# A change to a kernel

A Trainium2 kernel in Tile. Each change is traced through the code before it is run; then its result is given, and at the end why.

## The inputs

From the reference program:

~~~python
D_MODEL = 1024
BATCH = 1
SEQ = 256
DEPTH = 1
GRID_W = 64
CTX_LEN = 256
A_HEADS = 8
A_HEAD_DIM = 64
D_A = A_HEADS * A_HEAD_DIM
LORA_W = 64
LORA_A = 64
LORA_G = 128
B_HEADS = 8
B_HEAD_DIM = 64
D_B = B_HEADS * B_HEAD_DIM
WIN_H = 8
WIN_W = 16
N_EXPERTS = 16
N_GROUPS = 4
EXPERTS_PER_GROUP = N_EXPERTS // N_GROUPS
TOP_K = 2
D_EXPERT = 512
RMS_EPS = 1e-6
GN_EPS = 64e-5
IN_SPLITS = (D_A, D_A, D_A, 2 * LORA_W, 2 * LORA_A, LORA_G, D_B, D_B, D_B, D_MODEL, D_MODEL)
IN_COLS = sum(IN_SPLITS)
IN_OFFSETS = tuple(int(o) for o in np.cumsum(IN_SPLITS)[:-1])
kernel_name = 'hybrid_rwkv7_natten_moe_dit'
_drawn_inputs = setup_inputs
def setup_inputs(seed: int = 0) -> dict:
    key = jax.random.key(seed)
    ks = iter(jax.random.split(key, 40))
    D = D_MODEL
    def nrm(shape, s):
        return jax.random.normal(next(ks), shape, jnp.float32) * s
    inp = {}
    inp['x'] = nrm((BATCH, SEQ, D), 1.0)
    inp['c'] = nrm((BATCH, D), 1.0)
    inp['ctx'] = nrm((BATCH, CTX_LEN, D), 1.0)
    inp['c_ctx'] = nrm((D,), 1.0)
    inp['mod_w'] = nrm((DEPTH, D, 6 * D), 0.5 * D ** -0.5)
    inp['mod_b'] = nrm((DEPTH, 6 * D), 0.02)
    inp['norm1_g'] = 1.0 + nrm((DEPTH, D), 0.05)
    inp['norm2_g'] = 1.0 + nrm((DEPTH, D), 0.05)
    inp['w_in'] = nrm((DEPTH, D, IN_COLS), D ** -0.5)
    inp['rw_w0'] = jax.random.uniform(next(ks), (DEPTH, 2, D_A), jnp.float32, -6.0, 1.0)
    inp['rw_w_lora_b'] = nrm((DEPTH, 2, LORA_W, D_A), 0.5 * LORA_W ** -0.5)
    inp['rw_a0'] = nrm((DEPTH, 2, D_A), 0.5)
    inp['rw_a_lora_b'] = nrm((DEPTH, 2, LORA_A, D_A), 0.5 * LORA_A ** -0.5)
    inp['rw_g_lora_b'] = nrm((DEPTH, LORA_G, D_A), LORA_G ** -0.5)
    inp['rw_k_k'] = 0.85 + nrm((DEPTH, D_A), 0.05)
    inp['rw_k_a'] = 1.0 + nrm((DEPTH, D_A), 0.05)
    inp['rw_r_k'] = nrm((DEPTH, A_HEADS, A_HEAD_DIM), 0.1)
    inp['rw_ln_g'] = 1.0 + nrm((DEPTH, D_A), 0.05)
    inp['rw_ln_b'] = nrm((DEPTH, D_A), 0.02)
    inp['na_q_g'] = 1.0 + nrm((DEPTH, B_HEAD_DIM), 0.1)
    inp['na_k_g'] = 1.0 + nrm((DEPTH, B_HEAD_DIM), 0.1)
    inp['na_rpb'] = nrm((DEPTH, B_HEADS, 2 * WIN_H - 1, 2 * WIN_W - 1), 0.5)
    inp['proj_a'] = nrm((DEPTH, D_A, D), D_A ** -0.5)
    inp['proj_b'] = nrm((DEPTH, D_B, D), D_B ** -0.5)
    inp['w_out'] = nrm((DEPTH, D, D), D ** -0.5)
    inp['router_w'] = nrm((D, N_EXPERTS), D ** -0.5)
    inp['router_bias'] = nrm((N_EXPERTS,), 0.01)
    inp['moe_w1'] = nrm((DEPTH, N_EXPERTS, D, D_EXPERT), D ** -0.5)
    inp['moe_w3'] = nrm((DEPTH, N_EXPERTS, D, D_EXPERT), D ** -0.5)
    inp['moe_w2'] = nrm((DEPTH, N_EXPERTS, D_EXPERT, D), D_EXPERT ** -0.5)
    return inp
def setup_inputs(seed=0):
    import zlib
    import numpy as np
    out = dict(_drawn_inputs(seed))
    spreads = {}
    factors = {'rw_w_lora_b': 5.808,
     'rw_k_k': 8.374,
     'rw_k_a': 3.995,
     'rw_ln_g': 4.252,
     'rw_ln_b': 25.898,
     'na_q_g': 8.0,
     'na_k_g': 8.0,
     'na_rpb': 3.942}
    for name, (base, spread) in spreads.items():
        noise = np.random.default_rng([zlib.crc32(name.encode()), seed]).standard_normal(out[name].shape)
        drawn = base * np.exp(spread * noise) if base else spread * noise
        out[name] = jnp.asarray(drawn.astype(out[name].dtype))
    for name, factor in factors.items():
        out[name] = (out[name] * factor).astype(out[name].dtype)
    return out
~~~

## The kernel

This version passes the check below. Parts that the changes do not touch are left out, as marked.

~~~python
import math
from contextlib import ExitStack
import numpy as np
import concourse.bass as bass
import concourse.tile as tile
from concourse import mybir
from concourse._compat import with_exitstack
F32 = mybir.dt.float32
F32R = mybir.dt.float32r
U32 = mybir.dt.uint32
I32 = mybir.dt.int32
AF = mybir.ActivationFunctionType
ALU = mybir.AluOpType
AX = mybir.AxisListType
PSUM = bass.MemoryType.PSUM
D = 1024
KC = 8
ALPHA = math.exp(-0.5)
NEG = -1.0e30
CAP = 64
GROUPS = {"lw": (1536, 256), "lg": (1792, 128)}
for _i in range(2):
# ... lines 23 to 31 left out
    both = lambda *names: [(n, f) for n in names for f in range(2)]
    mods = [("mod", m, kc) for m in range(3) for kc in range(8)]
    def mix(ws, ms, k):
        out = []
        for w in ws:
            out.append(w)
            for _ in range(k):
                if ms:
                    out.append(ms.pop(0))
        return out + ms
# ... lines 42 to 46 left out
SEQ = _sequence()
ESEQ = [("m5", 0, kc) for kc in range(8)] + [(n, 2 * pr + e, k) for pr in range(8) for n in ("w1", "w3", "w2") for k in range(4) for e in range(2)]
def _constants():
# ... lines 50 to 55 left out
    r = p % 32
    c["selp"] = ((r[:, None] == 0) & (hh[None, :] == 0)) | ((r[:, None] == 16) & (hh[None, :] == 1))
    slot = (p % 64) // 32
    j = p % 32
# ... lines 60 to 75 left out
_CST = _constants()
_LATE = ("tri", "ones", "slots")
_EARLY = ("ident", "selm")
_CST = {n: _CST[n] for n in sorted(_CST, key=lambda n: n not in _EARLY)}
_COFF, NCST = {}, [0, 0]
# ... lines 81 to 84 left out
NEARLY = sum(_CST[_n].shape[1] for _n in _EARLY)
def _cols(v):
    return np.asarray(v).reshape(-1, 128).T
_VECS = [("c", 8), ("cctx", 8), ("n1g", 8), ("mb0", 8), ("mb1", 8), ("mbr", 24), ("n2g", 8), ("w0", 8), ("a0", 8), ("kk", 4), ("ka", 4), ("rk", 4),
         ("lng", 4), ("lnb", 4), ("qg", 1), ("kg", 1)]
_VOFF, _o = {}, 0
for _n, _w in _VECS:
    _VOFF[_n] = (_o, _w)
    _o += _w
NVEC = _o
def _pack(I):
    I = {k: np.asarray(v) for k, v in I.items()}
# ... lines 97 to 99 left out
    parts = dict(c=I["c"][0], cctx=I["c_ctx"], n1g=I["norm1_g"][0], n2g=I["norm2_g"][0], mb0=mb[0], mb1=mb[1], mbr=mb[2:5].reshape(-1), w0=I["rw_w0"][0].reshape(-1),
                 a0=I["rw_a0"][0].reshape(-1), kk=I["rw_k_k"][0], ka=I["rw_k_a"][0], rk=I["rw_r_k"][0].reshape(-1),
                 lng=I["rw_ln_g"][0], lnb=I["rw_ln_b"][0], qg=np.tile(I["na_q_g"][0], 2), kg=np.tile(I["na_k_g"][0], 2))
# ... lines 103 to 133 left out
FILL = [
# ... lines 135 to 139 left out
ORDER = [(("k0", 1), ("k1", 0))] * 3
WARM = {(w, 1, i): n for w, n in (("x", 4), ("y", 3), ("z", 2)) for i in range(3, 8)}
WARM.update({("gn", i): n for i, n in enumerate((4, 4, 10, 3, 5, 5))})
MIX = [7, 1]
DEEP = [3]
class Arena:
    def __init__(self, ap, n):
        self.ap, self.holes, self.peak, self.n = ap, [(0, n)], 0, n
    def get(self, *shape, top=False):
        n = int(np.prod(shape))
        m = -(-n // 8) * 8
        hs = sorted(self.holes, key=lambda h: (h[1] if h[1] < 2 * m else 10 ** 6, -h[0] if top else h[0]))
        for off, size in hs:
            if size >= m:
                self.holes.remove((off, size))
                if top:
                    at = off + size - m
                    if size > m:
                        self.holes.append((off, size - m))
                else:
                    at = off
                    if size > m:
                        self.holes.append((off + m, size - m))
                self.peak = max(self.peak, self.n - sum(s for _, s in self.holes))
                return Buf(self, at, m, n, shape)
        raise MemoryError(f"arena: {m} of {sorted(self.holes)}")
    def put(self, *bufs):
        for b in bufs:
            self.holes.append((b.off, b.size))
        out = []
        for off, size in sorted(self.holes):
            if out and out[-1][0] + out[-1][1] == off:
                out[-1] = (out[-1][0], out[-1][1] + size)
            else:
                out.append((off, size))
        self.holes = out
class Buf:
    def __init__(self, arena, off, size, n, shape):
        self.off, self.size = off, size
        ap = arena.ap[:, off:off + n]
        if len(shape) > 1:
            names = "abcde"[:len(shape)]
            ap = ap.rearrange("p (" + " ".join(names) + ") -> p " + " ".join(names),
                              **{q: s for q, s in zip(names[1:], shape[1:])})
        self.ap = ap
        self.r = ap.bitcast(F32R)
        self.arena = arena
    def parts(self, k):
        return [Buf(self.arena, self.off + i * self.size // k, self.size // k, self.size // k, (self.size // k,)) for i in range(k)]
    def __getitem__(self, i):
        return self.ap[i]
@with_exitstack
def hybrid_kernel(ctx: ExitStack, tc: tile.TileContext, a, out, dbg=None, stop=None):
    nc = tc.nc
    V, S, G, T = nc.vector, nc.scalar, nc.gpsimd, nc.tensor
    dbg = dbg or (lambda n, ap: None)
    NHI, NRAW = 2, 3
    NP, NQ, N2 = 8192 + 1024, 2048 * NHI, 4096
    NF = 52800 - NP - NQ - N2
    sb = ctx.enter_context(tc.tile_pool(name="sb", bufs=1))
    ps = ctx.enter_context(tc.tile_pool(name="ps", bufs=1, space=PSUM))
    def region(name, n, dt, side="left"):
        pool = tc.alloc_tile_pool(name="p_" + name, bufs=1, side=side)
        return pool, Arena(pool.tile([128, n], dt, name=name).bitcast(F32) if dt == F32R else pool.tile([128, n], dt, name=name), n)
    A = Arena(sb.tile([128, NF], F32, name="arena"), NF)
    ppool, P = region("arena_p", NP, F32R, "right")
    qpool, Q = region("arena_q", NQ, F32R)
    pool2, A2 = region("arena_2", N2, F32)
    def pa(name="pa"):
        return ps.tile([128, 512], F32, tag="a", name=name, bufs=4)
    def pb(name="pb"):
        return ps.tile([128, 512], F32, tag="b", name=name, bufs=4)
    own, other = [None], [False]
    ORDERED = mybir.DependencyInfo(mybir.DependencyClass.NoSync, mybir.DependencyReason.DATA)
    def mm(out, lhsT, rhs, start=True, stop=True):
        i = T.matmul(out, lhsT, rhs, start=start, stop=stop, skip_group_check=True)
        if not other[0]:
            own[0] = i.ins
        return i
    def warm(p, site, n=512):
        cb = lambda k, w: cst1[:, _COFF[k][1] - NEARLY:_COFF[k][1] - NEARLY + w // 2].bitcast(mybir.dt.bfloat16)
        before = own[0]
        for _ in range(WARM.get(site, 0)):
            i = T.matmul(p[:, 512 - n:], cb("ob", 128), cb("scanm", n), start=True, stop=True, skip_group_check=True)
            tc.add_manual_dep(i.ins, before.name, ORDERED, reason="not before")
    def split(dhi, dlo, src, eng):
        S.copy(dhi.bitcast(F32R), src)
        eng.tensor_tensor(dlo.bitcast(F32R), src, dhi, op=ALU.subtract)
    def rsqrt(dst, src, mul, add):
        V.tensor_scalar(dst, src, mul, add, op0=ALU.mult, op1=ALU.add)
        S.activation(dst, dst, AF.Sqrt)
        V.reciprocal(dst, dst)
    cst, cst1 = A.get(NEARLY), A.get(NCST[0] - NEARLY)
    vec = A.get(NVEC)
    C = {n: cst[:, o:o + w] if n in _EARLY else cst1[:, o - NEARLY:o - NEARLY + w] for n, (t, o, w) in _COFF.items() if t == 0}
    W = {n: vec[:, o:o + w] for n, (o, w) in _VOFF.items()}
# ... lines 236 to 258 left out
    xT = A.get(8, 512, top=True)
    S.activation(rstd[:, 0:1], sc[:, 0, 0:1], AF.Square)
    S.activation(rstd[:, 0:1], rstd[:, 0:1], AF.Sqrt)
    for st, src in ((1, xt), (0, ct)):
        c = slice(2 * st, 2 * st + 2)
        for i in range(2):
            S.activation(sq.ap, src[:, i, :], AF.Square, accum_out=rstd[:, 2 * st + i:2 * st + i + 1])
        rsqrt(rstd[:, c], rstd[:, c], 1.0 / D, 1e-6)
        for i in range(2):
            V.tensor_scalar(xn[:, 2 * st + i, :], src[:, i, :], rstd[:, 2 * st + i:2 * st + i + 1], None, op0=ALU.mult)
    def turn_x(st, k2):
        p = pb()
        for k in range(2):
            for i in range(2):
                kc = 2 * k2 + k
                T.transpose(p[:, (2 * k + i) * 128:(2 * k + i + 1) * 128], xn[:, 2 * st + i, kc * 128:(kc + 1) * 128], ident)
        (V.tensor_copy if k2 % 2 else S.copy)(xT[:, 2 * k2:2 * k2 + 2, st * 256:st * 256 + 256], p.rearrange("p (k t) -> p k t", k=2))
    mf = A.get(2, 8, 2)
    mrow, mcp = {}, {}
    def mod_rows(q):
        p = mcp.setdefault(0, None) or pb()
        mcp[0] = p
        for kc in range(8):
            g = kc % 4
            mm(p[32 * g:32 * g + 32, :], sc[:, kc, :], mw[q][:, kc, :], start=kc < 4, stop=kc >= 4)
        mrow[q] = A.get(512, top=True)
        S.copy(mrow[q].ap, p)
# ... lines 286 to 298 left out
    def h_split(kc):
        for st, s in ((1, 0), (0, 1)):
            c = slice(st * 256, st * 256 + 256)
            k = dict(scale=mf[:, 1, kc, s:s + 1], bias=mf[:, 0, kc, s:s + 1])
            S.activation(hh.r[:, st, kc, :], xT[:, kc, c], AF.Identity, **k)
            V.tensor_scalar(xT[:, kc, c], xT[:, kc, c], k["scale"], k["bias"], op0=ALU.mult, op1=ALU.add)
        V.tensor_tensor(hl.r[:, :, kc, :], xT[:, kc, :].rearrange("p (s t) -> p s t", s=2), hh[:, :, kc, :], op=ALU.subtract)
    n_loaded, n_used = [0], [0]
    def w_source(n, *k):
        if n == "mod":
            return a["modr"][k[0], k[1]], 256
        if n in ("pa", "pb"):
            return a["pab"][int(n == "pb"), k[0]], 256
        if n == "wo":
            return a["wout"][k[0]], 256
        w = GROUPS[n][1]
        o = _GOFF[n] + 4 * w * k[0]
        return a["win"][:, o:o + 4 * w], w
    def w_load():
        i = n_loaded[0]
        if i < len(SEQ):
            n_loaded[0] += 1
            src, w = w_source(*SEQ[i])
            ld(out=wraw[i % NRAW][:, :4 * w], in_=src)
        for _ in range(2):
            if e_loaded[0] < len(ring):
                e_load()
    ring, half, e_loaded, e_used = [], [], [0], [0]
    def e_load():
        i = e_loaded[0]
        e_loaded[0] += 1
        n, e, k = ESEQ[i]
        src = a["modr"][3, k] if n == "m5" else a[n][e, k]
        bufs = ring[i % len(ring)]
        for j, b in enumerate(bufs):
            ld(out=b.ap, in_=src[:, j * b.size:(j + 1) * b.size])
    def e_unit():
        i = e_used[0]
        e_used[0] += 1
        if i == e_loaded[0]:
            e_load()
        n = 256 if ESEQ[i][0] == "m5" else 512
        return [b[:, c:c + n] for b in ring[i % len(ring)] for c in range(0, b.size, n)]
    def ring_grow(arena, halves=False):
        most = lambda: max([0] + [n for _, n in arena.holes])
        while most() >= 1024:
            ring.append((arena.get(1024),))
        while halves and most() >= 512:
            half.append(arena.get(512))
            if len(half) == 2:
                ring.append(tuple(half))
                half.clear()
    def w_raw(*name):
        i = n_used[0]
        n_used[0] += 1
        assert SEQ[i] == name, (SEQ[i], name)
        return wraw[i % NRAW]
    n_split = [0]
    def w_unit(*name):
        raw = w_raw(*name)
        w = w_source(*name)[1]
        hi, lo = whi[n_split[0] % NHI], wlo[n_split[0] % NHI]
        split(hi[:, :4 * w], lo[:, :4 * w], raw[:, :4 * w], V)
        n_split[0] += 1
        w_load()
        v = lambda t: t.r[:, :4 * w].rearrange("p (k c) -> p k c", c=w)
        return v(hi), v(lo)
    def three(products):
        for i, m in enumerate(products):
            mm(*m)
            if i % 3 == 2 or i == len(products) - 1:
                yield
    def proj_fm(n, nt):
        w = GROUPS[n][1]
        res = [pa()[:, :nt] for _ in range(w // 128)]
        for hf in range(2):
            wh, wl = w_unit(n, hf)
            at = lambda t, k, c: t[:, k, c * 128:(c + 1) * 128]
            hs, us = ([t.r[:, 2 - nt // 256:, 4 * hf + k, :] for k in range(4)] for t in (hh, hl))
            ck = [(c, k) for c in range(len(res)) for k in range(4)]
            yield from three([(res[c], at(wh, k, c), x[k], hf == 0 and k == 0 and x is hs, False) for c, k in ck for x in (hs, us)]
                             + [(res[c], at(wl, k, c), hs[k], False, hf == 1 and k == 3) for c, k in ck])
        return res
    def proj_tm(n):
        res = [pa()[:, :256] for _ in range(4)]
        for hf in range(2):
            wh, wl = w_unit(n, hf)
            at = lambda t, tt, k: t.r[:, tt // 2, 4 * hf + k, tt % 2 * 128:tt % 2 * 128 + 128]
            tk = [(tt, k) for tt in range(4) for k in range(4)]
            yield from three([(res[tt], at(x, tt, k), wh[:, k, :], hf == 0 and k == 0 and x is hh, False) for tt, k in tk for x in (hh, hl)]
                             + [(res[tt], at(hh, tt, k), wl[:, k, :], False, hf == 1 and k == 3) for tt, k in tk])
        return res
    def run(g):
        while True:
            try:
                next(g)
            except StopIteration as e:
                return e.value
    filler = [None]
    fills = iter(FILL)
    def fill():
        for _ in range(next(fills, 0)):
            step()
    def step():
        other[0] = True
        if filler[0] is not None and next(filler[0], "end") == "end":
            filler[0] = None
        other[0] = False
    for _ in range(3):
# ... lines 408 to 410 left out
    FIRST = ("lw", "k0", "k1")
    fout = {n: [(pb if n == "k1" else pa)() for _ in range(2)] for n in FIRST if n != "k1"}
    fw = {}
    def first_split(n, q):
        if q % 2 == 0:
            fw[n] = w_raw(n, q // 2)
        i = n_split[0]
        n_split[0] += 1
        c = slice(512 * (i % 2), 512 * (i % 2) + 512)
        hi, lo = whi[i // 2 % NHI], wlo[i // 2 % NHI]
        split(hi[:, c], lo[:, c], fw[n][:, 512 * (q % 2):512 * (q % 2) + 512], V)
        if q % 2:
            w_load()
        return [t.r[:, c].rearrange("p (k c) -> p k c", k=2) for t in (hi, lo)]
    def first_mm(n, q, c):
        if c == 0:
            fw[n, q] = first_split(n, q)
        wh, wl = fw[n, q]
        for k in range(2):
            kc = 2 * q + k
            ws, ls = wh[:, k, c * 128:(c + 1) * 128], wl[:, k, c * 128:(c + 1) * 128]
            hs, us = (t.r[:, :, kc, :] for t in (hh, hl))
            mm(fout[n][c], ws, hs, start=kc == 0, stop=False)
            mm(fout[n][c], ws, us, start=False, stop=False)
            mm(fout[n][c], ls, hs, start=False, stop=kc == 7)
# ... lines 436 to 478 left out
    kk = [kfk[:, s, 1] for s in range(2)]
    ksq, rn = A.get(4, 512), A.get(512)
    for f in range(2):
        for q, p in enumerate(fout[f"k{f}"]):
            Q = 2 * f + q
            S.copy(kfk[:, :, 0, Q, :], st2(p))
            V.tensor_scalar(kfk[:, :, 1, Q, :], st2(p), W["kk"][:, Q:Q + 1], None, op0=ALU.mult)
            S.activation(ksq[:, Q, :], p, AF.Square, scale=W["kk"][:, Q:Q + 1])
    def k_norm():
        fill()
        p = pb()
        for Q in range(4):
            mm(p[32 * Q:32 * Q + 32, :], C["obc"], ksq[:, Q, :])
        V.tensor_scalar(rn.ap, p, 1e-12, None, op0=ALU.max)
        S.activation(rn.ap, rn.ap, AF.Sqrt)
        V.reciprocal(rn.ap, rn.ap)
    def k_norm2():
        fill()
        pq = [pb() for _ in range(4)]
        for Q in range(4):
            mm(pq[Q], C["selp"][32 * Q:32 * Q + 32, :], rn[32 * Q:32 * Q + 32, :])
        for Q in range(4):
            V.tensor_tensor(kfk[:, :, 1, Q, :], kfk[:, :, 1, Q, :], st2(pq[Q]), op=ALU.mult)
        A.put(ksq, rn)
    m2, m3, m4 = (mcol[:, i, :] for i in range(3))
    def mod_part(p, kc, b):
        for g in range(4):
            mm(p[32 * g:32 * g + 32, 0:256], sc[:, kc, :], b[g], start=kc == 0, stop=kc == 7)
# ... lines 507 to 521 left out
    def mod_gen01(rows):
        for m in range(2):
            yield from mod_gen(m, rows)
    def mixed(g, mods, k):
        n = n_split[0]
        while True:
            try:
                next(g)
            except StopIteration as e:
                return e.value
            if n_split[0] > n:
                n = n_split[0]
                for _ in range(k):
                    next(mods, None)
            yield
# ... lines 537 to 540 left out
    def rw_alloc(s):
        return dict(G=[], NT=A.get(32, 4, 8), BT=[])
    def rw_prep(s, R):
# ... lines 544 to 547 left out
        def low_rank(f):
            for i, (b, src, o) in enumerate(((wlb, lw, 0), (alb, la, 8))):
                p2 = [pb(), pb()]
                for q in range(2):
                    for d in range(2):
                        r_ = slice(64 * d, 64 * d + 64)
                        Q = 2 * f + q
                        mm(p2[d][:, q * 256:(q + 1) * 256], b[r_, Q * 128:(Q + 1) * 128], src[r_, t_])
                fill()
                for d in range(2):
                    for q in range(2):
                        Q = 2 * f + q
                        S.activation(tmps[d][i][:, q * 256:(q + 1) * 256], p2[d][:, q * 256:(q + 1) * 256], AF.Tanh, scale=0.5,
                                     bias=hb[:, o + 4 * d + Q:o + 4 * d + Q + 1])
        def decays(f, d):
            Qs = slice(2 * f, 2 * f + 2)
            sg, aa, cum, bk = tmps[d]
            E = Es[d]
# ... lines 566 to 574 left out
            for q in range(2):
                Q = 2 * f + q
                c = slice(q * 256, (q + 1) * 256)
                S.activation(aa[:, c], aa[:, c], AF.Identity, scale=hb[:, 16 + Q:17 + Q], bias=hb[:, 20 + Q:21 + Q])
            E4 = E.ap.rearrange("p (q c) t -> p q c t", q=2)
            for h in range(2):
# ... lines 581 to 652 left out
        G.memset(bass.AP(tensor=Xi.ap.tensor, offset=Xi.ap.offset, ap=[list(Xi.ap.ap[0]), [33, 32]]), 1.0)
# ... lines 654 to 666 left out
    def rw_chain(s, R):
        pc, GG, NT, BT, vt = (R[n] for n in ("pc", "G", "NT", "BT", "vt"))
        hd = [(h, d) for h in range(2) for d in range(2)]
        for i in range(8):
# ... lines 671 to 683 left out
            px = pb()
            warm(px, ("x", s, i), 256)
            for q in range(4):
                for h, d in hd:
# ... lines 688 to 699 left out
            if not last:
                py = pb()
                warm(py, ("y", s, i))
                for d in range(2):
                    for q in range(4):
# ... lines 705 to 712 left out
            if s:
                fill()
                pz = pb()
                warm(pz, ("z", s, i), 256)
                for q in range(4):
                    for d in range(2):
# ... lines 719 to 729 left out
    RC, RX = [dict(pc=A.get(2, 4, 8), vt=A.get(2, 2, 4, 64)) for _ in range(2)]
    vf = A.get(4, 256)
    tset = lambda: [A.get(512), A.get(512), A.get(512), A.get(16, 2, 32)]
    def values():
# ... lines 734 to 738 left out
        for q2 in range(2):
            p = pb()
            for q in range(2):
                for tt in range(2):
                    for h in range(2):
                        c0 = q * 256 + tt * 128
                        mm(p[64 * h:64 * h + 64, c0:c0 + 128], RX["vt"][:, h, tt, 2 * q2 + q, :], ident)
            S.copy(vf[:, 2 * q2:2 * q2 + 2, :], p.rearrange("p (q t) -> p q t", q=2))
        yield
    AT_ = {}
    def att_proj(g):
        kB, qB, vB, rq = AT_[g] = A.get(2, 512), A.get(2, 256), A.get(4, 256), A.get(2, 4)
        ksq, qsq, rk = A.get(2, 512), A.get(2, 256), A.get(512)
        for q, p in enumerate((yield from proj_fm(f"kB{g}", 512))):
            V.tensor_scalar(kB[:, q, :], p, W["kg"], None, op0=ALU.mult)
            S.activation(ksq[:, q, :], p, AF.Square)
        qs = yield from proj_fm(f"qB{g}", 256)
        p = pa()
# ... lines 757 to 760 left out
        for q, p in enumerate(qs):
            V.tensor_scalar(qB[:, q, :], p, W["qg"], None, op0=ALU.mult)
            S.activation(qsq[:, q, :], p, AF.Square)
        yield
        vs = yield from proj_tm(f"vB{g}")
# ... lines 766 to 772 left out
        V.tensor_scalar(rq.ap, rq.ap, 0.125, None, op0=ALU.mult)
        pq = [pa() for _ in range(2)]
        for q in range(2):
            mm(pq[q], C["selp"][32 * q:32 * q + 32, :], rk[32 * q:32 * q + 32, :])
        for q in range(2):
            V.tensor_tensor(kB[:, q, :], kB[:, q, :], pq[q], op=ALU.mult)
        A.put(qsq, rk)
        yield
    def receptances():
        RX["rf"] = A.get(4, 256)
        for f in range(2):
            for q, p in enumerate((yield from proj_fm(f"r{f}", 256))):
                S.copy(RX["rf"][:, 2 * f + q, :], p)
    lg = A.get(256)
    gA = []
    def ga_alloc():
        if not gA:
            gA.extend(A.get(512) for _ in range(4))
    def gates_a():
        ga_alloc()
        (p,) = yield from proj_fm("lg", 256)
        S.activation(lg.ap, p, AF.Tanh, scale=0.5)
        V.tensor_scalar(lg.ap, lg.ap, 0.5, 0.5, op0=ALU.mult, op1=ALU.add)
        for i in range(4):
            for c, p in enumerate((yield from proj_fm(f"gA{i}", 256))):
                S.activation(gA[i][:, c * 256:(c + 1) * 256], p, AF.Tanh, scale=0.5)
    P.put(hh.parts(2)[0])
    yb = [[P.get(2, 256, top=i == 0) for _ in range(2)] for i in range(2)]
    P.put(hl.parts(2)[0])
    ya = [[P.get(2, 256) for _ in range(2)] for _ in range(2)]
    ATB = {}
    NBI = 4
    def att_core(g):
        kB, qB, vB, rq = AT_[g]
        if g == 0:
            ATB["LG"] = [A.get(512) for _ in range(4)]
            ATB["PT"] = [A.get(4, 256) for _ in range(2)]
            ATB["BI"] = [A.get(6, 64) for _ in range(NBI)]
            ATB["ms"] = A.get(16), A.get(16)
        LG, PT, BI, (mx, sm) = (ATB[n] for n in ("LG", "PT", "BI", "ms"))
        todo = []
        def probs(b, h, L):
            p = pa()
            for kt in range(4):
                T.transpose(p[:, kt * 128:(kt + 1) * 128], L[:, kt * 128:(kt + 1) * 128], ident)
            S.copy(PT[h][:, :, b * 128:(b + 1) * 128], p.rearrange("p (k t) -> p k t", k=4))
        def out_(q):
            po = pa()
            for kt in range(4):
                for h in range(2):
                    c = 64 * (2 * q + h)
                    mm(po[64 * h:64 * h + 64, 0:256], vB[:, kt, c:c + 64], PT[h][:, kt, :], start=kt == 0, stop=kt == 3)
            S.copy(yb[g][0].r[:, q, :], po[:, 0:256])
            V.tensor_tensor(yb[g][1].r[:, q, :], po[:, 0:256], yb[g][0][:, q, :], op=ALU.subtract)
        n = 0
        for q in range(2):
            for h in range(2):
                H_ = 4 * g + 2 * q + h
                bi = BI[H_ % NBI]
                ld(out=bi.ap, in_=a["rpb"][:, H_ * 384:(H_ + 1) * 384].rearrange("p (s k) -> p s k", k=64))
                G.tensor_tensor(bi.ap, bi.ap, C["win"].unsqueeze(1).to_broadcast([128, 6, 64]), op=ALU.add)
            for b in range(2):
                pls = [pa(), pa()]
                for h in range(2):
                    r_ = slice(64 * h, 64 * h + 64)
                    mm(pls[h], qB[r_, q, b * 128:(b + 1) * 128], kB[r_, q, :])
                for h in range(2):
                    pl = pls[h]
                    H_ = 4 * g + 2 * q + h
                    i = 2 * H_ + b
                    L = LG[n % 4]
                    n += 1
                    s0 = 2 - 2 * b
                    rc_ = rq[:, b, 2 * q + h:2 * q + h + 1]
                    V.scalar_tensor_tensor(L[:, 256:512], pl[:, 256:512], rc_, BI[H_ % NBI][:, s0:s0 + 4, :].rearrange("p s k -> p (s k)"),
                                           op0=ALU.mult, op1=ALU.add)
                    S.activation(L[:, 0:256], pl[:, 0:256], AF.Copy, scale=rc_)
                    V.tensor_reduce(mx[:, i:i + 1], L.ap, axis=AX.X, op=ALU.max, negate=True)
                    S.activation(L.ap, L.ap, AF.Exp, bias=mx[:, i:i + 1], accum_out=sm[:, i:i + 1])
                    V.reciprocal(sm[:, i:i + 1], sm[:, i:i + 1])
                    V.tensor_scalar(L.ap, L.ap, sm[:, i:i + 1], None, op0=ALU.mult)
                    todo.append(lambda b=b, h=h, L=L: probs(b, h, L))
                    yield
                if b:
                    todo.append(lambda q=q: out_(q))
                while len(todo) > DEEP[0]:
                    todo.pop(0)()
                    yield
        for f in todo:
            f()
            yield
        A.put(kB, qB, vB, rq)
        if g == 1:
            A.put(*LG, *PT, *BI, mx, sm)
    def proj_y(n, i):
        p = pa()
        ws_, ls_ = w_unit(n, i)
        for c in range(2):
            o = p[:, c * 256:(c + 1) * 256]
            for k in range(4):
                ws, ls = ws_[:, k, c * 128:(c + 1) * 128], ls_[:, k, c * 128:(c + 1) * 128]
                yh, yl = (t.r[:, k % 2, :] for t in (ya if n == "pa" else yb)[k // 2])
                mm(o, ws, yh, start=k == 0, stop=False)
                mm(o, ws, yl, start=False, stop=False)
                mm(o, ls, yh, start=False, stop=k == 3)
            yield
        return p
    tB = []
    def tb_alloc():
        if not tB:
            tB.extend(A.get(512) for _ in range(5))
    def gates_b():
        tb_alloc()
        gt = tB[4]
        for i in range(4):
            for c, p in enumerate((yield from proj_fm(f"gB{i}", 256))):
                S.activation(gt[:, c * 256:(c + 1) * 256], p, AF.Tanh, scale=0.5)
            V.scalar_tensor_tensor(tB[i].ap, gt.ap, 1.0, (yield from proj_y("pb", i)), op0=ALU.add, op1=ALU.mult)
    def both_(a, b, k):
        while a or b:
            for _ in range(k):
                if b and next(b, "end") == "end":
                    b = None
                yield
            if a and next(a, "end") == "end":
                a = None
            yield
    done = set()
    def others():
        yield from values()
        done.add("v")
        yield from att_proj(0)
        yield from both_(att_core(0), att_proj(1), MIX[0])
        yield from receptances()
        done.add("r")
        rows = A.get(256, top=True)
        yield from both_(att_core(1), mod_gen01(rows), MIX[1])
        done.add("att")
        md = mod_gen(2, rows)
        yield from mixed(gates_a(), md, 1)
        yield from md
        done.add("gates")
        A.put(rows)
        yield from gates_b()
    filler[0] = others()
    def until(name):
        while name not in done:
            step()
    k_norm()
    tmps += [tset() for _ in range(2)]
    RC.update(rw_alloc(0))
    rw_prep(0, RC)
    until("v")
    for t in tmps:
        A.put(*t)
    A.put(kparts[0])
    nA, Xi, tmp = A.get(32, 32), A.get(32, 32), A.get(256)
    rw_solve(RC["NT"], nA, Xi, tmp)
    A.put(nA, Xi, tmp)
    zz = [A.get(2, 4, 2, 64) for _ in range(2)]
    for z in zz:
        G.memset(z.ap, 0.0)
    rest = A.get(4, 64), A.get(4, 2, 64)
    rs, sd = rest
    rw_chain(0, RC)
    until("r")
    A.put(*rest)
    A2.put(*RC["BT"])
    A.put(*RC["G"][0], *RC["G"][1], RC["NT"], RC["vt"], RC["pc"])
    t, rf = A.get(4, 256), RX["rf"]
    for Q in range(4):
        V.scalar_tensor_tensor(t[:, Q, :], rf[:, Q, :], W["rk"][:, Q:Q + 1], kf[1][:, Q, :], op0=ALU.mult, op1=ALU.mult)
    for q2 in range(2):
        p = pb()
        mm(p, C["ob"], t[:, 2 * q2:2 * q2 + 2, :].rearrange("p q t -> p (q t)"))
        v2 = vf[:, 2 * q2:2 * q2 + 2, :].rearrange("p q t -> p (q t)")
        V.tensor_tensor(v2, v2, p, op=ALU.mult)
    A.put(t)
    RX.update(rw_alloc(1))
    cum_ = A.get(512)
    tmps[:] = [[A.get(512), A.get(512), cum_, A.get(16, 2, 32)] for _ in range(2)]
    rw_prep(1, RX)
    A.put(cum_, *[t[i] for t in tmps for i in (0, 1, 3)], kparts[1], rf, lw, la, *Es, lora)
    nA, Xi, tmp = A.get(32, 32), A.get(32, 32), A.get(256)
    rest = A.get(4, 64), A.get(4, 2, 64)
    rs, sd = rest
    y = A.get(4, 256)
    ga_alloc()
    tb_alloc()
    ring_grow(A)
    rw_solve(RX["NT"], nA, Xi, tmp)
    A.put(nA, Xi, tmp)
    ring_grow(A)
    rw_chain(1, RX)
    dbg("y", y.ap)
    A2.put(*RX["BT"])
    A.put(*RX["G"][0], *RX["G"][1], RX["NT"], RX["vt"], RX["pc"], *zz, *rest)
    glb, late, x1 = A.get(512), A.get(128 + NCST[1]), A.get(2, D)
    ld(out=x1.ap, in_=a["x"])
    ld(out=glb.ap, in_=a["late"][:, :512])
    ld(out=late.ap, in_=a["late"][:, 512:])
    rwt = late[:, 0:128].rearrange("p (k e) -> p k e", e=16)
    C.update({n: late[:, 128 + o:128 + o + w] for n, (t, o, w) in _COFF.items() if t == 1})
    sq, rn = A.get(4, 256), A.get(256)
    rws, l3, rb = A.get(8, 16), A.get(16), A.get(16)
    ssq, rs2, std, junk = A.get(2, 3), A.get(2), A.get(2), A.get(256)
    tob = A.get(128)
    sco, sel, gate, gstd, one, oneb, s2 = [A.get(2, 16) for _ in range(7)]
    cmp, rank, best, grk, m1 = A.get(8, 4, 4), A.get(8, 4), A.get(2, 4), A.get(2, 4), A.get(2)
    ld(out=rb.ap, in_=a["row"].to_broadcast([128, 16]))
    pos, over = A.get(2, 16), A.get(2)
    ring_grow(A)
    fl = lambda b, i: b[:, 2 * i:2 * i + 2, :].rearrange("p q t -> p (q t)")
    for i in range(2):
        p = pb()
        warm(p, ("gn", i))
        mm(p, C["ob"], fl(y, i))
        V.scalar_tensor_tensor(fl(y, i), p, -1.0 / 64, fl(y, i), op0=ALU.mult, op1=ALU.add)
        S.activation(fl(sq, i), fl(y, i), AF.Square)
    fill()
    p = pb()
    warm(p, ("gn", 2), 256)
    for Q in range(4):
        mm(p[32 * Q:32 * Q + 32, 0:256], C["obc"], sq[:, Q, :])
    rsqrt(rn.ap, p[:, 0:256], 1.0 / 64, 64e-5)
    fill()
    pq = [pb() for _ in range(4)]
    for Q in range(4):
        warm(pq[Q], ("gn", 3), 256)
    for Q in range(4):
        mm(pq[Q][:, 0:256], C["selp"][32 * Q:32 * Q + 32, :], rn[32 * Q:32 * Q + 32, :])
    for Q in range(4):
        V.tensor_tensor(y[:, Q, :], y[:, Q, :], pq[Q][:, 0:256], op=ALU.mult)
        V.tensor_scalar(y[:, Q, :], y[:, Q, :], W["lng"][:, Q:Q + 1], W["lnb"][:, Q:Q + 1], op0=ALU.mult, op1=ALU.add)
    for i in range(2):
        G.tensor_tensor(fl(y, i), fl(y, i), fl(vf, i), op=ALU.add)
        p = pb()
        warm(p, ("gn", 4 + i))
        for q in range(2):
            mm(p[:, q * 256:(q + 1) * 256], glb[:, (2 * i + q) * 128:(2 * i + q + 1) * 128], lg.ap)
        V.tensor_tensor(fl(y, i), fl(y, i), p, op=ALU.mult)
        yh, yl = ya[i]
        S.copy(yh.r.rearrange("p q t -> p (q t)"), fl(y, i))
        V.tensor_tensor(yl.r.rearrange("p q t -> p (q t)"), fl(y, i), yh.ap.rearrange("p q t -> p (q t)"), op=ALU.subtract)
    dbg("ya", y.ap)
    while filler[0] is not None:
        step()
    pool2.release()
    pool2, A2 = region("arena_g", N2, F32R)
    mgh, mgl = A2.get(8, 256), A2.get(8, 256)
    for i in range(4):
        V.scalar_tensor_tensor(gA[i].ap, gA[i].ap, 1.0, run(proj_y("pa", i)), op0=ALU.add, op1=ALU.mult)
        V.tensor_tensor(gA[i].ap, gA[i].ap, tB[i].ap, op=ALU.add)
        mh = mgh[:, 2 * i:2 * i + 2, :].rearrange("p c t -> p (c t)")
        ml = mgl[:, 2 * i:2 * i + 2, :].rearrange("p c t -> p (c t)")
        S.activation(mh.bitcast(F32R), gA[i].ap, AF.Copy, scale=0.5)
        V.scalar_tensor_tensor(ml.bitcast(F32R), gA[i].ap, 0.5, mh, op0=ALU.mult, op1=ALU.subtract)
    A.put(*gA, *tB, lg, sq, rn, y, vf, cst1, glb)
    ppool.release()
    ppool, P = region("arena_p", NP, F32, "right")
    xT, m5r, mb5, junk5 = P.get(8, 256), P.get(D), P.get(256), P.get(256)
    ld(out=mb5.ap, in_=a["mb5"])
    gsl = [A.get(1) for _ in range(2)]
    ring_grow(P)
    ring_grow(A, True)
    dbg("mgh", mgh.ap), dbg("mgl", mgl.ap)
    G.tensor_tensor(rws.ap, rwt, m4.unsqueeze(2).to_broadcast([128, 8, 16]), op=ALU.mult)
    def side():
        for tt in range(2):
            for k4 in range(2):
                p = pb()
                for k in range(4):
                    T.transpose(p[:, k * 128:(k + 1) * 128], x1[:, tt, (4 * k4 + k) * 128:(4 * k4 + k + 1) * 128], ident)
                (S.copy if k4 else V.tensor_copy)(xT[:, 4 * k4:4 * k4 + 4, tt * 128:(tt + 1) * 128], p.rearrange("p (k t) -> p k t", k=4))
        p = pb()
        for kc in range(8):
            mm(p[0:1, 0:16], m3[:, kc:kc + 1], rwt[:, kc, :], start=kc == 0, stop=kc == 7)
        V.tensor_copy(l3[0:1, :], p[0:1, 0:16])
        p = pb()
        mm(p[:, 0:16], C["ones"][0:1, :], l3[0:1, :])
        V.tensor_copy(l3.ap, p[:, 0:16])
    BF = mybir.dt.bfloat16
    trib, onesb = (tob.ap.bitcast(BF)[:, 128 * i:128 * i + 128] for i in range(2))
    oneb = oneb.ap.rearrange("p t e -> p (t e)").bitcast(BF)[:, 0:32].rearrange("p (t e) -> p t e", t=2)
    V.tensor_copy(trib, C["tri"])
    V.tensor_copy(onesb, C["ones"])
    G.memset(cmp.ap, 0.0)
    plg, pss = [pb(), pb()], pb()
    for n4 in range(4):
        pp = [pa()[:, :256] for _ in range(2)]
        for hf in range(2):
            wh, wl = w_unit("wo", 2 * n4 + hf)
            for c, o in enumerate(pp):
                for k in range(4):
                    kc = 4 * hf + k
                    ws, ls = wh[:, k, c * 128:(c + 1) * 128], wl[:, k, c * 128:(c + 1) * 128]
                    mm(o, ws, mgh.r[:, kc, :], start=kc == 0, stop=False)
                    mm(o, ws, mgl.r[:, kc, :], start=False, stop=False)
                    mm(o, ls, mgh.r[:, kc, :], start=False, stop=kc == 7)
            if n4 == 0 and hf == 0:
                side()
        p = pb()
        pv = p.rearrange("p (t c) -> p t c", t=2)
        for c, o in enumerate(pp):
            j = 2 * n4 + c
            V.scalar_tensor_tensor(xT[:, j, :], o, m2[:, j:j + 1], xT[:, j, :], op0=ALU.mult, op1=ALU.add)
            if n4 == 3:
                S.activation(junk.ap, xT[:, j, :], AF.Square)
            for tt in range(2):
                mm(plg[tt][:, 0:16], xT[:, j, tt * 128:(tt + 1) * 128], rws[:, j, :], start=j == 0, stop=j == 7)
            if n4 == 3:
                for tt in range(2):
                    mm(pss[:, 16 * tt:16 * tt + 1], junk[:, tt * 128:(tt + 1) * 128], C["ones"][:, 0:1], start=c == 0 and tt == 0, stop=c == 1)
            for tt in range(2):
                T.transpose(pv[:, tt, c * 128:(c + 1) * 128], xT[:, j, tt * 128:(tt + 1) * 128], ident)
        if n4 < 3:
            for tt in range(2):
                S.activation(junk.ap, pv[:, tt, :], AF.Square, accum_out=ssq[:, tt, n4:n4 + 1])
            V.tensor_copy(x1[:, :, n4 * 256:(n4 + 1) * 256], pv)
        if n4 == 0:
            S.activation(std.ap, ssq[:, :, 0], AF.Sqrt)
        if n4 == 2:
            V.tensor_reduce(rs2.ap, ssq.ap, axis=AX.X, op=ALU.add)
            V.tensor_scalar(rs2.ap, rs2.ap, 1.0 / D, 1e-6, op0=ALU.mult, op1=ALU.add)
    V.scalar_tensor_tensor(std.ap, pss[:, 0:32:16], 1.0 / D, rs2.ap, op0=ALU.mult, op1=ALU.add)
    S.activation(std.ap, std.ap, AF.Sqrt)
    V.reciprocal(rs2.ap, std.ap)
    S.copy(x1[:, :, 768:1024], pv)
    A.put(*wraw, junk, rws)
    P.put(xT)
    ring_grow(P)
    ring_grow(A, True)
    pool2.release()
    qpool.release()
    dbg("x1", x1.ap)
    pm5 = pa()
    for kc in range(8):
        mod_part(pm5, kc, e_unit())
    A.put(sc)
    for tt in range(2):
        V.scalar_tensor_tensor(sco[:, tt, :], plg[tt][:, 0:16], rs2[:, tt:tt + 1], l3.ap, op0=ALU.mult, op1=ALU.add)
    S.activation(sco.ap, sco.ap, AF.Sigmoid)
    rb = rb.ap.unsqueeze(1).to_broadcast([128, 2, 16])
    V.tensor_tensor(sel.ap, sco.ap, rb, op=ALU.add)
    def ranks(dst, c, v):
        n = v.shape[1]
        b = lambda ap, i: ap.unsqueeze(i)
        V.tensor_tensor(c, b(v, 2).to_broadcast([128, n, 4, 4]), b(v, 3).to_broadcast([128, n, 4, 4]), op=ALU.is_gt)
        for k in range(1, 4):
            V.tensor_tensor(c[:, :, k, 0:k], v[:, :, 0:k], v[:, :, k:k + 1].to_broadcast([128, n, k]), op=ALU.is_ge)
        V.tensor_reduce(dst, c, axis=AX.X, op=ALU.add)
    e4 = lambda b: b.ap.rearrange("p t (g e) -> p (t g) e", e=4)
    ranks(rank.ap, cmp.ap, e4(sel))
    V.scalar_tensor_tensor(e4(s2), rank.ap, 1.5, e4(sel), op0=ALU.is_lt, op1=ALU.mult)
    V.tensor_scalar(rank.ap, rank.ap, 1.5, None, op0=ALU.is_lt)
    V.tensor_reduce(best.ap.rearrange("p t g -> p (t g)"), e4(s2), axis=AX.X, op=ALU.add)
    ranks(grk.ap, cmp[:, 0:2], best.ap)
    bb = grk.ap.rearrange("p t g -> p (t g)").unsqueeze(2).to_broadcast([128, 8, 4])
    for o in (oneb, one.ap):
        V.scalar_tensor_tensor(o.rearrange("p t (g e) -> p (t g) e", e=4), bb, 0.5, rank.ap, op0=ALU.is_lt, op1=ALU.mult)
    p = pb()
    mm(p[:, 0:32], trib, oneb, start=True, stop=False)
    mm(p[:, 16:32], onesb, oneb[:, 0, :], start=False, stop=True)
    V.scalar_tensor_tensor(pos.ap, p[:, 0:32].rearrange("p (t e) -> p t e", t=2), 1.0, one.ap, op0=ALU.add, op1=ALU.mult)
    dbg("pos", pos.ap)
    pool2, M = region("arena_m", N2 + NQ - 2560, F32)
    qpool, MR = region("arena_r", 2560, F32R)
    yh, yl = [[MR.get(512) for _ in range(2)] for _ in range(2)]
    ot = [MR.get(256) for _ in range(2)]
    xe, oh = M.get(2, 8, 128), [M.get(2, 2, 64) for _ in range(2)]
    hT, sil = M.get(4, 128), M.get(512)
    ring_grow(A, True)
    ring_grow(M, True)
    while e_loaded[0] < len(ring):
        e_load()
    def gather(pr):
        o = oh[pr % 2]
        for tt in range(2):
            for e in range(2):
                V.tensor_scalar(o[:, tt, e, :], C["slots"], pos[:, tt, 2 * pr + e:2 * pr + e + 1], rs2[:, tt:tt + 1],
                                op0=ALU.is_equal, op1=ALU.mult)
        for k4 in range(2):
            p = pa()
            for k in range(4):
                kc = 4 * k4 + k
                for tt in range(2):
                    mm(p[:, k * 128:(k + 1) * 128], x1[:, tt, kc * 128:(kc + 1) * 128], o[:, tt].rearrange("p e s -> p (e s)"),
                       start=tt == 0, stop=tt == 1)
            for k in range(4):
                kc = 4 * k4 + k
                dst, src = xe[:, pr % 2, kc, :], p[:, k * 128:(k + 1) * 128]
                if k4:
                    S.activation(dst, src, AF.Identity, scale=m4[:, kc:kc + 1], bias=m3[:, kc:kc + 1])
                else:
                    V.tensor_scalar(dst, src, m4[:, kc:kc + 1], m3[:, kc:kc + 1], op0=ALU.mult, op1=ALU.add)
    def weights(pr):
        o = oh[pr % 2]
        p = pa()
        for e in range(2):
            for tt in range(2):
                mm(p[64 * e:64 * e + 64, 256:257], o[:, tt, e, :], gstd[:, tt, 2 * pr + e:2 * pr + e + 1], start=tt == 0, stop=tt == 1)
        for tt in range(2):
            T.transpose(p[:, tt * 128:(tt + 1) * 128], o[:, tt].rearrange("p e s -> p (e s)"), ident)
        S.copy(gsl[pr % 2].ap, p[:, 256:257])
        V.tensor_scalar(ot[pr % 2].r, p[:, 0:256], 0.0, None, op0=ALU.is_gt)
    def combine(pr):
        for n2 in range(2):
            for tt in range(2):
                for y_ in (yh, yl):
                    mm(acc[tt][n2], ot[pr % 2].r[:, tt * 128:(tt + 1) * 128], y_[n2].r, start=pr == 0 and y_ is yh, stop=pr == 7 and y_ is yl)
    gather(0)
    V.tensor_tensor(gate.ap, sco.ap, one.ap, op=ALU.mult)
    V.tensor_reduce(m1.ap, gate.ap, axis=AX.X, op=ALU.add)
    V.reciprocal(m1.ap, m1.ap)
    V.tensor_tensor(gate.ap, gate.ap, m1.ap.unsqueeze(2).to_broadcast([128, 2, 16]), op=ALU.mult)
    V.tensor_tensor(gstd.ap, gate.ap, std.ap.unsqueeze(2).to_broadcast([128, 2, 16]), op=ALU.mult)
    dbg("gate", gate.ap)
    acc = [[pb() for _ in range(2)] for _ in range(2)]
    def late_rows():
        S.copy(junk5.ap, pm5[:, 0:256])
        G.tensor_tensor(mb5.ap, mb5.ap, junk5.ap, op=ALU.add)
        for g in range(4):
            p = pa()
            mm(p[:, 0:256], C["ones"][32 * g:32 * g + 1, :], mb5[32 * g:32 * g + 1, :])
            S.copy(m5r[:, g * 256:(g + 1) * 256], p[:, 0:256])
        V.tensor_reduce(over[:, 0:1], pos.ap.rearrange("p t e -> p (t e)"), axis=AX.X, op=ALU.max)
        p = pa()
        T.transpose(p[0:1, 0:128], over[:, 0:1], ident)
        V.tensor_reduce(over[0:1, 0:1], p[0:1, 0:128], axis=AX.X, op=ALU.max)
        V.tensor_scalar(over.ap.bitcast(I32)[:, 1:2], over[:, 0:1], float(CAP), None, op0=ALU.is_gt)
    with tc.manual_schedule(engines={mybir.EngineType.PE}):
        for pr in range(8):
            ph = []
            for w in ("w1", "w3"):
                p = pa()
                ph.append(p)
# ... lines 1209 to 1261 left out
        V.tensor_scalar(pos.ap, pos.ap, float(CAP), None, op0=ALU.is_gt)
        V.tensor_tensor(gate.ap, gate.ap, pos.ap, op=ALU.mult)
# ... lines 1264 to 1293 left out
def _build(nc, arrays, dbg=None, stop=None):
    aps = {n: nc.dram_tensor(f"in_{n}_dram", v.shape, mybir.dt.from_np(v.dtype), kind="ExternalInput").ap()
           for n, v in arrays.items()}
    out = nc.dram_tensor("out_0_dram", (1, 256, 1024), F32, kind="ExternalOutput").ap()
    with tile.TileContext(nc) as tc:
        return hybrid_kernel(tc, aps, out, dbg(nc) if dbg else None, stop)
def kernel(**inputs):
    import concourse.bacc as _bacc
    from concourse.bass_utils import run_bass_kernel_spmd as _run
    nc = _bacc.Bacc("TRN2", target_bir_lowering=False, num_devices=1)
    arrays = _pack(inputs)
    _build(nc, arrays)
    r = _run(nc, [{f"in_{n}_dram": v for n, v in arrays.items()}], core_ids=[0])
    return r.results[0]["out_0_dram"]
~~~

## The check

Each version is built for the chip and then run in the instruction-level simulator with its race detector on. The run must end, and the outputs must be finite and agree with the reference within bounds. A version can fail by a data race, a semaphore race, a deadlock, NaN or inf, wrong values, a read of memory that it has not written, or a refusal by the build. The simulator fills memory that was never written with NaN and refuses most reads of bytes that still belong to an earlier tile. Tile gives a tile its slot at its first write; tiles of one tag take their slots in the order in which the code first writes them, while other ready work may be reordered; a deadlock over slots is found when the kernel is built. The race detector takes semaphore waits and drains, with what follows from them, as order. Queue order serves between TensorE's matmuls and transposes, except in the row-tile case below; on another engine it does not order a compute instruction's write after an earlier compute instruction's read, whatever the distance. It also counts as data races, when nothing orders them, two engines on one PSUM bank and 32-partition quadrant, reads included; two matmuls from different row tiles of one tiling mode into one bank and quadrant; and two Pool instructions in which different Q7 cores both read or both write the same 16 partitions, the cores being counted from each operand's start partition. A wait on an engine's compute instruction covers its earlier compute instructions. Most reads of SBUF or PSUM bytes last written under another tensor's name are refused, padding included.

## Change 1, to the kernel above

~~~diff
--- before.py
+++ after.py
@@ -983,6 +983,10 @@
     pos, over = A.get(2, 16), A.get(2)
     ring_grow(A)
     fl = lambda b, i: b[:, 2 * i:2 * i + 2, :].rearrange("p q t -> p (q t)")
+    S.activation(std[:, 0:1], y[:, 0, 0:1], AF.Square)
+    S.activation(std[:, 0:1], std[:, 0:1], AF.Sqrt)
+    for Q in range(4):
+        S.activation(vf[:, Q, :], vf[:, Q, :], AF.Identity, bias=W["lnb"][:, Q:Q + 1])
     for i in range(2):
         p = pb()
         warm(p, ("gn", i))
@@ -995,17 +999,17 @@
     for Q in range(4):
         mm(p[32 * Q:32 * Q + 32, 0:256], C["obc"], sq[:, Q, :])
     rsqrt(rn.ap, p[:, 0:256], 1.0 / 64, 64e-5)
+    for Q in range(4):
+        V.tensor_scalar(y[:, Q, :], y[:, Q, :], W["lng"][:, Q:Q + 1], None, op0=ALU.mult)
     fill()
-    pq = [pb() for _ in range(4)]
+    pq = [pb() for _ in range(2)]
+    warm(pq[0], ("gn", 3))
+    warm(pq[1], ("gn", 3))
     for Q in range(4):
-        warm(pq[Q], ("gn", 3), 256)
-    for Q in range(4):
-        mm(pq[Q][:, 0:256], C["selp"][32 * Q:32 * Q + 32, :], rn[32 * Q:32 * Q + 32, :])
-    for Q in range(4):
-        V.tensor_tensor(y[:, Q, :], y[:, Q, :], pq[Q][:, 0:256], op=ALU.mult)
-        V.tensor_scalar(y[:, Q, :], y[:, Q, :], W["lng"][:, Q:Q + 1], W["lnb"][:, Q:Q + 1], op0=ALU.mult, op1=ALU.add)
+        mm(pq[Q // 2][:, Q % 2 * 256:Q % 2 * 256 + 256], C["selp"][32 * Q:32 * Q + 32, :], rn[32 * Q:32 * Q + 32, :])
     for i in range(2):
-        G.tensor_tensor(fl(y, i), fl(y, i), fl(vf, i), op=ALU.add)
+        V.tensor_tensor(fl(y, i), fl(y, i), pq[i], op=ALU.mult)
+        V.tensor_tensor(fl(y, i), fl(y, i), fl(vf, i), op=ALU.add)
         p = pb()
         warm(p, ("gn", 4 + i))
         for q in range(2):
~~~

### Trace

1. The hunks, in order.
- Hunk 1a: two new ScalarE activations, Square then Sqrt, write `std[:, 0:1]` and read `y[:, 0, 0:1]`.
- Hunk 1b: the `lnb` bias moves onto `vf[:, Q, :]`, in place on ScalarE, Q = 0..3.
- Hunk 2a: the `lng` scale moves ahead of the normalisation, in place on `y[:, Q, :]` on VectorE.
- Hunk 2b: `pq` shrinks from four tiles of tag "b" to two. `warm` goes from four calls of 256 columns to two calls of 512 columns.
- Hunk 2c: the `selp` matmul for Q now writes `pq[Q // 2]`, columns `Q % 2 * 256` onward.
- Hunk 2d: the multiply by `pq[i]` covers 512 columns and moves into the `i` loop. The `vf` add moves from GpSimd to VectorE.

2. Hunk 1a. Is `y[:, 0, 0:1]` written before this read? `y = A.get(4, 256)` comes before `rw_chain(1, RX)`. The writing lines of `rw_chain` are left out. The printed group norm opens with `mm(p, C["ob"], fl(y, i))`, which reads `y[:, 0:2, :]` and so contains this element, with no write to `y` between the two reads. The new read therefore meets the same bytes. The value is sqrt(y²) = |y|, finite whenever y² is. `std = A.get(2)` is a range of the single tile "arena", so no new tensor name appears. Is the stray value used? `S.activation(std.ap, ssq[:, :, 0], AF.Sqrt)` at `n4 == 0` overwrites both columns before any read. The ScalarE neighbours, Square then Sqrt on one element, are a read-after-write inside a Tile tile, for which Tile generates the wait. Closed.

3. Hunk 1b and the algebra. Before, with c the centred `y`: ((c·rn)·lng + lnb) + vf. After: (c·lng)·rn + (vf + lnb). The two agree up to fp32 rounding. Is `vf` final when the bias is added? `V.tensor_tensor(v2, v2, p, op=ALU.mult)` is traced well before, and the only later printed reader is the add in hunk 2d, so the bias is neither multiplied nor added twice. `W["lnb"][:, Q:Q + 1]` is a [128, 1] SBUF pointer, a legal bias form. `_VECS` gives `lnb` four columns, matching Q = 0..3.

4. Hunk 2a. Does the early scale disturb the variance? `S.activation(fl(sq, i), fl(y, i), AF.Square)` is traced before the new `tensor_scalar`, and the variance matmuls read `sq`, not `y`. ScalarE reads `y` and VectorE then overwrites it: a write-after-read across engines on the arena tile, which Tile records from its access history. The statistics use the unscaled values.

5. Hunk 2b, slots and warm-ups. Tag "b" has `bufs=4`, each tile [128, 512] fp32, 2 KiB per partition, one bank. Live tiles in the `i` loop: `pq[0]`, `pq[1]`, and `p` for i = 0 and i = 1, at most four. The variance tile `p` is released after `rsqrt`, which waits on nothing later. No slot cycle forms. `WARM[("gn", 3)]` is 3, so each `pq` tile takes three matmuls on `p[:, 0:]`, all 512 columns and 128 partitions. `cb("scanm", 512)` has the width that `warm(p, ("gn", i))` uses with default n = 512; the layout in `_constants` is left out. The operand is bf16 in SBUF and the output fp32 in one bank, both legal.

6. Hunk 2c, values. The loop by hand:
- Q = 0: `selp[0:32]`, `rn[0:32]`, into `pq[0][:, 0:256]`.
- Q = 1: `selp[32:64]`, `rn[32:64]`, into `pq[0][:, 256:512]`.
- Q = 2: `selp[64:96]`, `rn[64:96]`, into `pq[1][:, 0:256]`.
- Q = 3: `selp[96:128]`, `rn[96:128]`, into `pq[1][:, 256:512]`.

Each matmul has `start=True, stop=True`. The start of Q = 1 clears the written-bits of the bank but not the data of Q = 0, and nothing accumulates afterwards. The warm-up data is overwritten in all 512 columns. The layout (q t) matches `fl(y, i)`, where q = Q % 2 and i = Q // 2. The indices are right.

7. Hunk 2c, ordering. Do two row tiles now share a bank? The Trainium skill, "TensorE: Matmul & The Clock Gate", states that the row of the tile position follows the start partition of `lhsT` and `rhs`, and that K = 32 slices at partitions 32i land in distinct row groups and run concurrently. Q = 0 starts at partition 0, Q = 1 at partition 32: row tiles (0, 0) and (32, 0), both with K = 32 and M = 128, so one tiling mode. The output `pq[0][:, ...]` spans 128 partitions, so both write all four quadrants of the same bank. The Trainium skill, "PSUM — Partial Sum Buffer", states that different row tiles may not access one bank at the same time, that software must synchronise them, and that two such writes into one bank and quadrant raise the collision error. Disjoint columns do not help, since the guard is by bank and quadrant.

8. Does any line order Q = 0 before Q = 1? They are traced back to back in `for Q in range(4)`. `mm` is `T.matmul(..., skip_group_check=True)` and adds no dependency. The manual edge in `warm` is `NoSync` and touches only the warm-up matmuls. Both matmuls need `rn`, written whole by `V.reciprocal(dst, dst)`, which orders each after VectorE and not one after the other. `fill()` is called before `pq` is created and adds no edge between the pair. Two TensorE writes to one tile get queue order only, and the check says queue order does not serve across row tiles. Should the scheduler place a filler matmul between them, it depends on neither, so it brings no wait on Q = 0. The removed form `pq = [pb() for _ in range(4)]` gave each row tile its own bank, and that separation was the guard. Q = 2 and Q = 3, rows 64 and 96, repeat the conflict in `pq[1]`.

9. Hunk 2d. `V.tensor_tensor(fl(y, i), fl(y, i), pq[i], op=ALU.mult)` has one PSUM input, which is allowed, and reads a bank fully written. The add has two SBUF inputs, both starting at partition 0, so the quadrant hang condition is not met. The removed GpSimd add takes only Tile-generated waits with it; the VectorE chain on `fl(y, i)` is a read-after-write sequence that Tile tracks. `vf` now comes from ScalarE, a tracked cross-engine read. SBUF use does not grow.

10. Weighing. Steps 2 to 6 and 9 close: values agree, reads are of written bytes, slots suffice, operands are legal. Steps 7 and 8 leave one fault, present on every schedule: matmuls from row tiles 0 and 32, both K = 32, write the bank of `pq[0]` in the same quadrants with no semaphore wait or drain between them, and rows 64 and 96 do likewise in `pq[1]`. The check names this case as a data race. The printed lines show nothing that would refuse the build earlier. The forecast is a PSUM bank conflict reported at the Q = 1 `selp` matmul against Q = 0.

Verdict before the run: it fails with a data race (chance of passing: 5 in 100).

### Result

The version failed with a data race.

~~~text
PsumBankConflict: PSUM bank conflict (core 0): PE WRITE(pb_4434) and the earlier PE WRITE(pb_4434) both use PSUM bank 7, partitions 0-31, and nothing orders them: the earlier instruction is PE instruction #3027 and engine PE is only synchronized with PE instructions through #3014. PSUM collision: two Tensor Engine matmuls from different row tiles (stationary operands at SBUF partitions 0 and 32, tiling mode 32x128) write the same PSUM bank quadrant (partitions 0-127 and 0-127) without ordering. The PE array runs different row tiles of one tiling mode concurrently; on trn2 this is NRT error 1004 (PSUM_COLLISION) at 4 or more fp32 columns per matmul and silently wrong sums at 1-2 columns.
Prior Instruction I-4442 :  PE Matmult wait:S[DVE_49]>=544 out=[dt.float32@pb_4434_set:[[512, 128], [1, 256]]] in=[dt.float32@arena_61_set+15888:[[35392, 32], [1, 256]], dt.float32@arena_61_set+296:[[35392, 32], [1, 128]]] start_tensor_calc=True stop_tensor_calc=True tile_size=(32, 128) tile_position=(0, 0) 
Current Instruction I-4443 :  PE Matmult out=[dt.float32@pb_4434_set+256:[[512, 128], [1, 256]]] in=[dt.float32@arena_61_set+1148432:[[35392, 32], [1, 256]], dt.float32@arena_61_set+1132840:[[35392, 32], [1, 128]]] start_tensor_calc=True stop_tensor_calc=True tile_size=(32, 128) tile_position=(32, 0)  update:S[PE_49]+=8
~~~

## Trying a fix

Steps 7 and 8 found it: pb_4434 is `pq[0]`, PE #3027 (I-4442) the Q = 0 `selp` matmul from partition 0, I-4443 Q = 1 from 32, writing at column 256 of bank 7. The patch gives each row tile its own bank, hence four tiles.

~~~diff
--- before.py
+++ after.py
@@ -1003,11 +1003,12 @@
         V.tensor_scalar(y[:, Q, :], y[:, Q, :], W["lng"][:, Q:Q + 1], None, op0=ALU.mult)
     fill()
-    pq = [pb() for _ in range(2)]
+    pq = [pb() for _ in range(4)]
     warm(pq[0], ("gn", 3))
     warm(pq[1], ("gn", 3))
     for Q in range(4):
-        mm(pq[Q // 2][:, Q % 2 * 256:Q % 2 * 256 + 256], C["selp"][32 * Q:32 * Q + 32, :], rn[32 * Q:32 * Q + 32, :])
+        mm(pq[Q][:, 0:256], C["selp"][32 * Q:32 * Q + 32, :], rn[32 * Q:32 * Q + 32, :])
     for i in range(2):
-        V.tensor_tensor(fl(y, i), fl(y, i), pq[i], op=ALU.mult)
+        for Q in (2 * i, 2 * i + 1):
+            V.tensor_tensor(y[:, Q, :], y[:, Q, :], pq[Q][:, 0:256], op=ALU.mult)
         V.tensor_tensor(fl(y, i), fl(y, i), fl(vf, i), op=ALU.add)
         p = pb()
~~~

Each `selp` matmul now owns a tile of tag "b", so no two of the four row tiles meet in one bank. The four `pq` tiles fill all four slots; `p` for i = 0 waits for the multiply by `pq[0]`, which depends on no later tile, so no cycle forms. The early bias and scale, the wide VectorE add and the 512-column warm-ups stay. Values beyond the abort remain untested, a small risk. Chance of passing: 93 in 100.

The patched version passed the check.

The run confirms that one bank per row tile cures the fault, with the early scale, the moved bias, the VectorE add and the 512-column warm-ups kept; no hunk was tested alone, and the patched version was not run on a chip. It gives up the packing into two tiles and the 512-column multiply. With every slot of tag "b" filled, `p` for i = 0 must wait for the multiply by `pq[0]`.

## Why change 1 failed

The rule that decides the case comes from the message, the check and the Trainium skill, "PSUM — Partial Sum Buffer": different row tiles of one tiling mode must not write one bank and quadrant unsynchronised, whatever the columns, and queue order does not serve. Before the change, four live tiles of tag "b" gave each row tile its own bank. A chip would be harmed: at 256 fp32 columns per matmul, message and skill both give error 1004.

The trace in hindsight. The forecast was right, and steps 7 and 8 decided it. The failing run also shows that the build accepted the kernel, so two `pq` tiles caused no slot deadlock. The patched version passes the comparison with the reference, which bears out the algebra of steps 3 and 4 and the early read of `y` in step 2, though that step rested on the left-out `rw_chain` writes. Step 5 rested on the left-out `_constants` layout; the patched version keeps its two 512-column warm-ups and passes. The conflict in `pq[1]` was never reported by itself, since the message gives only the first one, and the multiply over 512 columns of step 9 was not run to a compared output.

To carry over. When a change packs several matmul outputs into one PSUM tile, check the start partition of each matmul's operands: slices in different row groups, such as K = 32 slices at different 32-partition starts, are different row tiles. Where two of one tiling mode write the same quadrant, they need a bank each, or a semaphore wait or drain between them, even with disjoint columns.
